# A change to a kernel

A Trainium2 kernel in Tile. Each change is traced through the code before it is run; then its result is given, and at the end why.

## The inputs

From the reference program:

~~~python
D_MODEL = 2048
BATCH = 1
SEQ = 256
DEPTH = 1
CHUNK = 64
Q_BLOCK = 128
ATT_HEADS = 4
ATT_HEAD_DIM = 128
ATT_V_DIM = 2 * ATT_HEAD_DIM
ATT_WIDTH = ATT_HEADS * ATT_V_DIM
ROPE_THETA = 10000.0
CONV_CH = D_MODEL - ATT_WIDTH
CONV_WIDTH = 31
QK_COLS = ATT_HEADS * 2 * ATT_HEAD_DIM
IN_COLS = 2 * QK_COLS + ATT_WIDTH + 2 * CONV_CH
MIX_WIDTH = ATT_WIDTH + CONV_CH
FFN_HIDDEN = int(math.ceil(8 * D_MODEL / 3 / 256) * 256)
EPS = 1e-6
LN_EPS = 1e-5
kernel_name = "hybrid_diffattn_conformerconv_block"
_drawn_inputs = setup_inputs
def setup_inputs(seed: int = 0) -> dict:
    key = jax.random.key(seed)
    ks = jax.random.split(key, 20)
    f32 = jnp.float32
    L = DEPTH
    d = ATT_HEAD_DIM
    nrm = lambda k, shape, s: jax.random.normal(k, shape, f32) * s
    return {
        "x": jax.random.normal(ks[0], (BATCH, SEQ, D_MODEL), f32),
        "norm1_g": 1.0 + nrm(ks[1], (L, D_MODEL), 0.02),
        "w_in": nrm(ks[2], (L, D_MODEL, IN_COLS), D_MODEL ** -0.5),
        "q_norm_g": 1.0 + nrm(ks[3], (L, d), 0.02),
        "k_norm_g": 1.0 + nrm(ks[4], (L, d), 0.02),
        "lambda_q1": nrm(ks[5], (L, d), 0.1),
        "lambda_k1": nrm(ks[6], (L, d), 0.1),
        "lambda_q2": nrm(ks[7], (L, d), 0.1),
        "lambda_k2": nrm(ks[8], (L, d), 0.1),
        "subln_g": 1.0 + nrm(ks[9], (L, ATT_V_DIM), 0.02),
        "conv_w": nrm(ks[10], (L, CONV_WIDTH, 1, CONV_CH), CONV_WIDTH ** -0.5),
        "conv_b": nrm(ks[11], (L, CONV_CH), 0.02),
        "conv_ln_g": 1.0 + nrm(ks[12], (L, CONV_CH), 0.02),
        "conv_ln_b": nrm(ks[13], (L, CONV_CH), 0.02),
        "w_out": nrm(ks[14], (L, MIX_WIDTH, D_MODEL), MIX_WIDTH ** -0.5),
        "norm2_g": 1.0 + nrm(ks[15], (L, D_MODEL), 0.02),
        "w_gate": nrm(ks[16], (L, D_MODEL, FFN_HIDDEN), D_MODEL ** -0.5),
        "w_up": nrm(ks[17], (L, D_MODEL, FFN_HIDDEN), D_MODEL ** -0.5),
        "w_down": nrm(ks[18], (L, FFN_HIDDEN, D_MODEL), FFN_HIDDEN ** -0.5),
    }
def setup_inputs(seed=0):
    import zlib
    import numpy as np
    out = dict(_drawn_inputs(seed))
    spreads = {}
    factors = {'norm1_g': 2.857,
     'q_norm_g': 5.88,
     'k_norm_g': 5.66,
     'lambda_k2': 3.823,
     'subln_g': 5.333,
     'conv_b': 3.369,
     'conv_ln_g': 6.362,
     'conv_ln_b': 7.004,
     'norm2_g': 4.373}
    for name, (base, spread) in spreads.items():
        noise = np.random.default_rng([zlib.crc32(name.encode()), seed]).standard_normal(out[name].shape)
        drawn = base * np.exp(spread * noise) if base else spread * noise
        out[name] = __import__('jax').numpy.asarray(drawn.astype(out[name].dtype))
    for name, factor in factors.items():
        out[name] = (out[name] * factor).astype(out[name].dtype)
    return out
~~~

## The kernel

This version passes the check below. Parts that the changes do not touch are left out, as marked.

~~~python
import bisect
import math
from collections import deque
from contextlib import ExitStack
import numpy as np
import concourse.bass as bass
import concourse.tile as tile
from concourse import mybir
from concourse.masks import make_identity
from concourse._compat import with_exitstack
F32 = mybir.dt.float32
F32R = mybir.dt.float32r
AF = mybir.ActivationFunctionType
ALU = mybir.AluOpType
AX = mybir.AxisListType
P = 128
D = 2048
S = 256
NM = S // P
CHUNK = 64
H = 4
DH = 128
E = 2 * DH
CC = 1024
NCT = CC // P
W = 31
FF = 5632
KD = D // P
N = 512
LINE = 128
EPS = 1e-6
LN_EPS = 1e-5
LAMBDA_INIT = 0.8 - 0.6 * math.exp(0.0)
THETA = 10000.0
MASKED = -3.0e38
ROWS = (("norm1_g", "g1", KD), ("norm2_g", "g2", KD), ("subln_g", "sg", 2),
        ("conv_b", "cb", NCT), ("conv_ln_g", "lg", NCT), ("conv_ln_b", "lb", NCT))
VECS = ("q_norm_g", "k_norm_g", "lambda_q1", "lambda_k1", "lambda_q2", "lambda_k2")
NR = sum(n for _, _, n in ROWS)
AT = {key: sum(n for _, _, n in ROWS[:i]) for i, (_, key, _) in enumerate(ROWS)}
NK = 2
WARM = 17
XPARTS = (range(0, 1), range(1, 2)) + tuple(range(k, k + 2) for k in range(2, 16, 2))
CONV_BLOCKS = (2, 2, 2, 2)
H_FROM = 5
AHEAD = 2
ROUND_AHEAD, MINUS_AHEAD = 3, 5
RAW_BUFS = 4
AUX = 4
MINUS_FROM = 8
LAG = (3, 2, 6)
HL_BUFS = 4
KTILE_US = 1.30
TAP_US = 0.396
CHAIN_US = 0.127
LO_US = 0.568
FGROUPS = (4, 4, 3)
HK = KD // 2
NS = 4
REST = [k for k in range(KD) if k % HK >= NS]
TWOS = [tuple(REST[i : i + 2]) for i in range(0, len(REST), 2)]
ORDER = "sgGsgGsUUsUu"
FIRST = "gugusGsUsGsU"
Q1, Q6, Q7, Q5, Q2, Q4, Q3, QX = range(8)
PRODUCTS = ((Q6, 5, 1), (Q7, 6, 2), (Q5, 4, 3), (Q1, 0, 5), (Q2, 1, 6), (Q4, 2, 0), (Q3, 3, 4))
DOWN = (dict(pairs=((1, 0), (1, 1), (2, 0)), order=("sgGsgGgsuUuUu",) * 2),
        dict(pairs=((4, 0), (4, 1), (5, 0)), order=("sgGsgGgsuUuUu",) * 2),
        dict(pairs=((8, 0), (8, 1), (9, 0)), order=("sGsGgsUUu", "sGsGGsUUu")))
RAW_AHEAD = 5
LOAD_AHEAD, DMA_AHEAD, SUMS_AHEAD, HI_AHEAD, LO_AHEAD = 9, 5, 5, 4, 3
BLOCKS = 2 * KD + 1
TO_TRANSPOSE = 5
def rope_constants():
    inv = np.float32(THETA) ** (-np.arange(0, DH, 2, dtype=np.float32) / np.float32(DH))
    ang = np.arange(S, dtype=np.float32)[:, None] * inv[None, :].astype(np.float32)
    c, s = np.cos(ang), np.sin(ang)
    return np.ascontiguousarray(
        np.stack([np.concatenate([c, c], -1), np.concatenate([-s, s], -1)], 1).astype(np.float32)
    )
@with_exitstack
def tile_block(
    ctx: ExitStack,
    tc: tile.TileContext,
    x, xt, conv_w, vecs, rope, wts, out, placed_at,
):
    nc = tc.nc
    PSUM = bass.MemoryType.PSUM
    act, dve, pool, pe, sp = nc.scalar, nc.vector, nc.gpsimd, nc.tensor, nc.sync
    const = ctx.enter_context(tc.tile_pool(name="const", bufs=1))
    wp = ctx.enter_context(tc.tile_pool(name="wp", bufs=4))
    early = ctx.enter_context(tc.tile_pool(name="early", bufs=2))
    prestack = ExitStack()
    pre = prestack.enter_context(tc.tile_pool(name="pre", bufs=2))
    once = prestack.enter_context(tc.tile_pool(name="once", bufs=1))
    small = prestack.enter_context(tc.tile_pool(name="small", bufs=4))
    acc_ps = ctx.enter_context(tc.tile_pool(name="acc", bufs=4, space=PSUM))
    aux_ps = ctx.enter_context(tc.tile_pool(name="aux", bufs=AUX, space=PSUM))
    h = [pre.tile([P, D], F32, tag=f"h{m}", name=f"h{m}", bufs=1) for m in range(NM)]
    rstd2 = [const.tile([P, 1], F32, tag=f"rstd2_{m}", name=f"rstd2_{m}") for m in range(NM)]
    ident = const.tile([P, P], F32, tag="ident", name="ident")
    make_identity(nc, ident)
    arena = [const.tile([P, BLOCKS, P], F32R, tag=f"l{x}", name=f"l{x}") for x in ("hi", "lo")]
    neghalf = once.tile([P, 8], F32, tag="neghalf", name="neghalf")
    pool.memset(neghalf, -0.5)
    def warm_up(n):
        warm = aux_ps.tile([P, N], F32, tag="aux", name="ps_warm")
        for _ in range(n):
            pe.transpose(warm[:, :P], ident, ident)
    warm_up(WARM)
    cols = once.tile([P, NR], F32, tag="cols", name="cols")
    halves_of_x = [early.tile([P, HK, S], F32, tag="wb", name="xt") for _ in range(2)]
    def x_load(ks, queue):
        i, k = divmod(ks[0], HK)
        n = len(ks)
        queue.dma_start(out=halves_of_x[i][:, k : k + n].rearrange("p k s -> p (k s)"),
                        in_=xt[:, NR + ks[0] * S : NR + (ks[0] + n) * S])
    head = pre.tile([P, NK * N], F32, tag="lod", name="head", bufs=1)[:, : NR + S]
    act.dma_start(out=head, in_=xt[:, : NR + S])
    x_load(XPARTS[1], act)
    pool.tensor_scalar(cols, head[:, :NR], 1.0, 0.0, ALU.mult, ALU.add)
    act.copy(small.tile([P, 8], F32, tag="rsq", name="first"), neghalf)
    def col(key, k):
        return cols[:, AT[key] + k : AT[key] + k + 1]
    cw = pre.tile([P, LINE * 2], F32, tag="cw", name="cw", bufs=1)[:, : NCT * W].rearrange("p (c w) -> p c w", c=NCT)
    gcs = {}
    neg_lam = once.tile([P, 1], F32, tag="neg_lam", name="neg_lam")
    rt = pre.tile([P, NM, 2, DH], F32, tag="vb", name="rt")
    gb = pre.tile([P, 2, DH], F32, tag="att", name="gb", bufs=4)
    lamv = pre.tile([P, 4, DH], F32, tag="vc", name="lamv")
    def late_loads():
        sp.dma_start(out=cw.rearrange("p c w -> p (c w)"), in_=conv_w)
        for t, v in ((gb, vecs[:2]), (lamv, vecs[2:])):
            sp.dma_start(out=t, in_=v.rearrange("(o v) d -> o v d", o=1).to_broadcast(list(t.shape)))
        sp.dma_start(out=rt, in_=rope.rearrange("(m p) c d -> p m c d", p=P))
    def late_constants():
# ... lines 136 to 142 left out
        for i, key in enumerate("qk"):
            for m in range(NM):
                t = pre.tile([P, 2, DH], F32, tag=f"gcs{key}{m}", name=f"gcs{key}{m}", bufs=1)
# ... lines 146 to 149 left out
        lp = pre.tile([P, 2, DH], F32, tag="att", name="lp", bufs=4)
        for i in range(2):
            pool.tensor_tensor(lp[:, i, :], lamv[:, 2 * i, :], lamv[:, 2 * i + 1, :], ALU.mult)
        yield from lag(4)
        dve.tensor_reduce(ls, lp, AX.X, ALU.add)
    ls = once.tile([P, 2], F32, tag="ls", name="ls")
    def negative_lambda():
        le = once.tile([P, 2], F32, tag="le", name="le")
        act.activation(le, ls, AF.Exp)
        pool.tensor_tensor(neg_lam, le[:, 1:2], le[:, 0:1], ALU.subtract)
        pool.tensor_scalar(neg_lam, neg_lam, 1.0, -LAMBDA_INIT, ALU.mult, ALU.add)
    def rsqrt_mean(dst, ss, n, eps):
        k = dst.shape[-1]
        t = small.tile([P, 8], F32, tag="rsq", name="rsq")
        pool.tensor_scalar(t[:, :k], ss, 1.0 / n, eps, ALU.mult, ALU.add)
        pool.tensor_tensor(dst, t[:, :k], neghalf[:, :k], ALU.pow)
    slot = [0]
    halves = {}
    def lhs_pair(pfx, k):
        if k % 2 == 0:
            halves[pfx] = lhs_two(pfx, k)
        return tuple(t[:, k % 2, :] for t in halves[pfx])
    def lhs_two(pfx, k):
        at = slot[0] % (KD // 2) * 4
        slot[0] += 1
        return arena_two(at)
    def arena_two(at):
        return tuple(a[:, at : at + 4].rearrange("p (k m) c -> p k (m c)", k=2) for a in arena)
    def split_scaled(pair, src, scale):
        hi, lo = pair
        act.activation(hi, src, AF.Copy, scale=scale)
        dve.scalar_tensor_tensor(lo, src, scale, hi.bitcast(F32), ALU.mult, ALU.subtract)
    running = []
    def start(gen):
        running.append(gen)
    def resume():
        for g in list(running):
            if next(g, StopIteration) is StopIteration:
                running.remove(g)
    def lag(n):
        for _ in range(n):
            yield
    held = [0]
    def room(n, hold=0):
        while held[0] + n > AUX:
            yield
        held[0] += hold
# ... lines 197 to 199 left out
    def spend(us):
        credit[0] -= us
    def run_side():
        credit[0] = min(credit[0] + KTILE_US, KTILE_US)
        while side and credit[0] > 0:
            side_step()
    def side_step():
        two = side[:2]
        turn[0] += 1
        q = two[turn[0] % len(two)]
        spend(TAP_US if len(two) > 1 else TAP_US + CHAIN_US)
        q.popleft()()
        if not q:
            side.remove(q)
    chunks = []
    before = {}
    def block(w, cols, ks, xs, done=None, bkey=None, first=True, last=True, spare=False, cuts=()):
        ks = list(ks)
        cols = [(cols, N)] if isinstance(cols, int) else cols
# ... lines 219 to 222 left out
        while i < len(ks):
            part = ks[i : i + (cuts.pop(0) if cuts else NK * N // width)]
            i += len(part)
            chunks.append(dict(w=w, k0=part[0], nk=len(part), cols=cols, width=width, xs=xs, bkey=bkey,
                               first=part[0] == ks[0] and first, last=last and i == len(ks),
                               done=done if i == len(ks) else None, spare=spare, by_dma=False,
                               load=load_chunk, round=round_chunk,
                               split=split_chunk, multiply=multiply))
    next_weight = [0]
    def weights(parts):
        n = sum(w for _, _, _, w in parts)
        src = wts[next_weight[0] : next_weight[0] + P * n].rearrange("(p n) -> p n", n=n)
        placed_at.append((next_weight[0], n, parts))
        next_weight[0] += P * n
        return src
    def load_chunk(c):
        view = lambda t: t.rearrange("p (k n) -> p k n", n=c["width"])[:, : c["nk"]]
        c["view"] = view
        if c.get("spare_raw"):
            c["raw"] = view(early.tile([P, 4 * N], F32, tag="wb", name="raw")[:, : NK * N])
        else:
            c["raw"] = view(wp.tile([P, NK * N], F32, tag="raw", name="raw", bufs=RAW_BUFS))
        ks = c["ks"] if "ks" in c else range(c["k0"], c["k0"] + c["nk"])
        c["src"] = src = weights([(c["w"], k, col, n) for k in ks for col, n in c["cols"]])
        sp.dma_start(out=c["raw"].rearrange("p k n -> p (k n)"), in_=src)
    def minus_chunk(c):
        c["lo"] = c["view"](pre.tile([P, NK * N], F32R, tag="lod", name="lod", bufs=1))
        act.activation(c["lo"], c["raw"], AF.Copy, scale=-1.0)
        pool.dma_start(out=c["lo"].rearrange("p k n -> p (k n)"), in_=c["src"].bitcast(F32R), accum_op=ALU.add)
    def round_chunk(c):
        c["hi"] = c["view"](wp.tile([P, NK * N], F32R, tag="whi", name="whi", bufs=HL_BUFS))
        act.copy(c["hi"], c["raw"])
        if c["by_dma"]:
            c["lo"] = c["view"](wp.tile([P, NK * N], F32R, tag="wlo", name="wlo", bufs=HL_BUFS))
            act.activation(c["lo"], c["raw"], AF.Copy, scale=-1.0)
            pool.dma_start(out=c["lo"].rearrange("p k n -> p (k n)"), in_=c["src"].bitcast(F32R), accum_op=ALU.add)
    def split_chunk(c):
        if "lo" not in c:
            c["lo"] = c["view"](wp.tile([P, NK * N], F32R, tag="wlo", name="wlo", bufs=HL_BUFS))
            dve.tensor_tensor(c["lo"], c["raw"], c["hi"].bitcast(F32), ALU.subtract)
            spend(LO_US * c["nk"] * c["width"] / N)
    def operand(xs, k):
        while (pair := xs(k)) is None:
            while side:
                side_step()
            resume()
        return pair
    accs = {}
    def multiply(c):
        hi, lo = c["hi"], c["lo"]
        key = c["bkey"]
        if c["first"]:
            if c["spare"]:
# ... lines 276 to 278 left out
                accs[key] = [aux_ps.tile([P, N], F32, tag="aux", name="acc") for _ in range(NM)]
            else:
                accs[key] = [acc_ps.tile([P, N], F32, tag="acc", name="acc") for _ in range(NM)]
# ... lines 282 to 284 left out
        def first_half(m, j):
            ms = slice(m * P, (m + 1) * P)
            xhi, xlo = operand(c["xs"], c["k0"] + j)
            pe.matmul(ps[m], xhi[:, ms], hi[:, j, :], start=c["first"] and j == 0, stop=False)
            pe.matmul(ps[m], xlo[:, ms], hi[:, j, :], start=False, stop=False)
        def second_half(m, j):
            ms = slice(m * P, (m + 1) * P)
            xhi, _ = operand(c["xs"], c["k0"] + j)
            pe.matmul(ps[m], xhi[:, ms], lo[:, j, :], start=False, stop=c["last"] and j == nk - 1)
# ... lines 294 to 313 left out
    def earlier(at, i, n):
        k = bisect.bisect_left(at, i) - n
        return at[k] if k >= 0 else None
    def may_load(i):
        c = chunks[i]
        if "kind" not in c:
            return False
        if "sides" in c:
            o = earlier(pair_at, i, 2)
            return "hi" in forms and (o is None or o in parted)
        o = earlier(two_at, i, RAW_BUFS)
        return o is None or o in parted or (o in rounded and chunks[o]["by_dma"])
    def load_until(n, forced=False):
        while loaded[0] < min(n, len(chunks)):
            i = loaded[0]
            if not (forced or may_load(i)):
                return
            loaded[0] += 1
            if i in before:
                before[i]()
            chunks[i]["load"](chunks[i])
    def may_sum(i):
        o = earlier(pair_at, i, 1)
        return "sides" not in chunks[i] or (loaded[0] > i and (o is None or o in parted))
    def sums_of(i):
        c = chunks[i]
        if "sides" in c and "t" not in c:
            load_until(i + 1, True)
            o = earlier(pair_at, i, 1)
            if o is not None:
                part_of(o)
            pair_sums(c)
    def minus_of(i):
        load_until(i + 1, True)
        minus_chunk(chunks[i])
    def may_round_raw(t, i):
        c = chunks[i]
        if "sides" not in c:
            return True
        o = earlier(pair_at, i, 2)
        return loaded[0] > i and o is not None and o < t
    def round_of(i):
        if i not in rounded:
            rounded.add(i)
            load_until(i + 1, True)
            sums_of(i)
            chunks[i]["round"](chunks[i])
    def part_of(i):
        if i not in parted:
            parted.add(i)
            round_of(i)
            chunks[i]["split"](chunks[i])
    def run_chunks():
        n = len(chunks)
        pair_at.extend(i for i, c in enumerate(chunks) if "sides" in c)
        two_at.extend(i for i, c in enumerate(chunks) if "kind" in c and "sides" not in c)
        at = dict(part=0, dma=0, sums=0, round=0, minus=0, raw=0)
        first = next(i for i, c in enumerate(chunks) if "kind" in c)
        def until(what, do, stop, only=lambda c: True, may=lambda i: True):
            while at[what] < min(n, stop) and may(at[what]):
                if only(chunks[at[what]]):
                    do(at[what])
                at[what] += 1
# ... lines 377 to 399 left out
    rstd1 = [once.tile([P, 1], F32, tag=f"rstd1_{m}", name=f"rstd1_{m}") for m in range(NM)]
    ss1 = [small.tile([P, D // N], F32, tag=f"ss1_{m}", name=f"ss1_{m}", bufs=1) for m in range(NM)]
    def square_sum(src, accum, **kw):
        junk = pre.tile([P, N], F32, tag="junk", name="junk", bufs=1)
        act.activation(junk[:, : src.shape[-1]], src, AF.Square, accum_out=accum, **kw)
    def h_load(i):
        m, cs = i % NM, slice(i // NM * D // 2, (i // NM + 1) * D // 2)
        sp.dma_start(out=h[m][:, cs], in_=x[m * P : (m + 1) * P, cs])
        h_loaded.append(i)
    h_loaded = []
    def x_part(ks):
        for k in ks:
            xT[k] = lhs_pair("x", k)
            src = halves_of_x[k // HK][:, k % HK] if k else head[:, NR:]
            split_scaled(xT[k], src, col("g1", k) if k > 1 else head[:, AT["g1"] + k : AT["g1"] + k + 1])
    def x_rest():
# ... lines 416 to 425 left out
        for m in range(NM):
            ss = small.tile([P, 1], F32, tag="ss1", name="ss1")
# ... lines 428 to 432 left out
    NB = N // P
    HN = N // 2
    UP = NB * (S + W - 1)
    upad = [pre.tile([P, -(-UP // LINE) * LINE], F32, tag=f"upad{b}", name=f"upad{b}", bufs=1)[:, :UP].rearrange(
# ... lines 437 to 439 left out
    y = pre.tile([P, NCT, S], F32, tag="y", name="y", bufs=1)
    def glu_done(c0, nct, ps):
# ... lines 442 to 446 left out
        for m in range(NM):
            sig.append(pre.tile([P, HN], F32, tag="p1", name="sig"))
# ... lines 449 to 451 left out
        for m in range(NM):
            u = pre.tile([P, HN], F32, tag="wt", name="u", bufs=4)
# ... lines 454 to 458 left out
        pt = aux_ps.tile([P, 2, S], F32, tag="aux", name="ps_u")
# ... lines 460 to 469 left out
    def tap(k, ct):
        src = upad[ct // NB][:, ct % NB, k : k + S]
        wk = cw[:, ct, k : k + 1]
        dve.scalar_tensor_tensor(y[:, ct, :], src, wk, y[:, ct, :], ALU.mult, ALU.add)
        if k == W - 1:
            tapped[ct // NB] += 1
            if tapped[ct // NB] == NB:
                start(conv_back(ct // NB))
    tapped = [0, 0]
    ytok = {}
    stats = [small.tile([P, 2, dve.BN_STATS_DIM], F32, tag=f"stats{m}", name=f"stats{m}", bufs=1) for m in range(NM)]
    mixc = {}
    mixa = {}
    def conv_back(b):
# ... lines 484 to 486 left out
        for m in range(NM):
            pt = aux_ps.tile([P, N], F32, tag="aux", name="ps_y")
# ... lines 489 to 504 left out
        act.activation(small.tile([P, 8], F32, tag="rsq", name="first"), neghalf, AF.Silu)
        mv = small.tile([P, NM, 2], F32, tag="mv", name="mv", bufs=1)
        for m in range(NM):
            dve.bn_aggr(mv[:, m, :], stats[m].rearrange("p a b -> p (a b)"))
        lnr = small.tile([P, NM], F32, tag="lnr", name="lnr", bufs=1)
        rsqrt_mean(lnr, mv[:, :, 1], 1.0, LN_EPS)
        lnb = small.tile([P, NM], F32, tag="lnb", name="lnb", bufs=1)
# ... lines 512 to 519 left out
        for b in range(2):
            for t in range(NB // 2):
                yield from room(1)
                pt = aux_ps.tile([P, 2, S], F32, tag="aux", name="ps_ln")
# ... lines 524 to 527 left out
                for j in range(2):
                    ct = b * NB + 2 * t + j
                    z = pre.tile([P, N], F32, tag="va", name="z")[:, :S]
                    act.activation(z, pt[:, j, :], AF.Silu, bias=col("lb", ct), scale=col("lg", ct))
                    hi = pre.tile([P, S], F32R, tag="mchi", name=f"mchi{ct}", bufs=NCT)
                    lo = pre.tile([P, S], F32R, tag="mclo", name=f"mclo{ct}", bufs=NCT)
# ... lines 534 to 538 left out
    v_sb = [pre.tile([P, H * E], F32, tag=f"v{m}", name=f"v{m}", bufs=1) for m in range(NM)]
    qkT = {key: pre.tile([P, 2 * H, S], F32, tag=f"{key}T", name=f"{key}T", bufs=1) for key in "qk"}
# ... lines 541 to 554 left out
    def qk_rows(key, b, m, ps):
        G = N // DH
        spend(1.65)
        ss = small.tile([P, G], F32, tag="ssq", name="ssq")
        for j in range(G):
            square_sum(ps[:, j * DH : (j + 1) * DH], ss[:, j : j + 1], scale=rstd1[m])
        f = small.tile([P, G], F32, tag="fq", name="fq")
        rsqrt_mean(f, ss, DH, EPS)
        pool.tensor_scalar(f, f, rstd1[m], 0.0, ALU.mult, ALU.add)
        yield from lag(LAG[0])
        qn = pre.tile([P, G, DH], F32, tag="va", name="qn")
# ... lines 566 to 568 left out
        t1 = pre.tile([P, G, DH], F32, tag="vb", name="t1")
        t2 = pre.tile([P, G, DH], F32, tag="vc", name="t2")
        tab = gcs[key, m]
        hd = DH // 2
        bc = lambda ap, n: ap.unsqueeze(1).to_broadcast([P, G, n])
        dve.tensor_tensor(t1, qn, bc(tab[:, 0, :], DH), ALU.mult)
        dve.tensor_tensor(t2[:, :, :hd], qn[:, :, hd:], bc(tab[:, 1, :hd], hd), ALU.mult)
        dve.tensor_tensor(t2[:, :, hd:], qn[:, :, :hd], bc(tab[:, 1, hd:], hd), ALU.mult)
        dve.tensor_tensor(t1, t1, t2, ALU.add)
        yield from lag(LAG[2])
        yield from room(1)
        pt = aux_ps.tile([P, G, P], F32, tag="aux", name="ps_qk")
        for j in range(G):
            pe.transpose(pt[:, j, :], t1[:, j, :], ident)
        act.copy(qkT[key][:, b * G : (b + 1) * G, m * P : (m + 1) * P], pt)
        placed.add((key, b, m))
    wTs = {}
    def attend_scores(hd):
# ... lines 587 to 589 left out
        for m in range(NM):
            L = (m + 1) * P
            sc = aux_ps.tile([P, 2, S], F32, tag="aux", name="ps_s")
# ... lines 593 to 599 left out
        for m in range(NM):
            L = (m + 1) * P
            sc = scs[m]
            dve.memset(sc[:CHUNK, :, L - CHUNK : L], MASKED)
            nmx = small.tile([P, 2], F32, tag="nmx", name="nmx")
# ... lines 605 to 608 left out
        for m in range(NM):
            L = (m + 1) * P
            pr = pre.tile([P, 2, S], F32, tag="pr", name="pr", bufs=4)
            sm = small.tile([P, 2], F32, tag="sm", name="sm")
# ... lines 613 to 620 left out
        for m in range(NM):
            r = small.tile([P, 2], F32, tag="r", name="r")
            dve.reciprocal(r, sms[m])
            a1 = small.tile([P, 1], F32, tag="a1", name="a1")
# ... lines 625 to 630 left out
        for m in range(NM):
            L = (m + 1) * P
            p1 = pre.tile([P, S], F32, tag="p1", name="p1")
# ... lines 634 to 637 left out
        for m in range(NM):
            L = (m + 1) * P
            wt = pre.tile([P, S], F32, tag="wt", name="wt", bufs=4)
            dve.scalar_tensor_tensor(wt[:, :L], prs[m][:, 0, :L], rs[m][:, 0:1], p1s[m][:, :L], ALU.mult, ALU.add)
            wts.append(wt)
        spend(0.4)
        yield from lag(4)
        yield from room(1)
        pt = aux_ps.tile([P, 3, P], F32, tag="aux", name="ps_wt")
# ... lines 647 to 649 left out
        wT = qkT["q"][:, 2 * hd : 2 * hd + 2, :].rearrange("p g s -> p (g s)")[:, : 3 * P].rearrange("p (k s) -> p k s", k=3)
        act.copy(wT, pt)
        wTs[hd] = wT
    def v_done(b, ps):
        for m in range(NM):
            act.activation(v_sb[m][:, b * N : (b + 1) * N], ps[m], AF.Copy, scale=rstd1[m])
        yield
        for hd in (2 * b, 2 * b + 1):
            start(attend_values(hd))
            yield
    def attend_values(hd):
# ... lines 661 to 666 left out
        o = aux_ps.tile([P, NM, E], F32, tag="aux", name="ps_o")
# ... lines 668 to 672 left out
        ss = small.tile([P, NM], F32, tag="sso", name="sso")
        for m in range(NM):
            square_sum(o[:, m, :], ss[:, m : m + 1])
        r = small.tile([P, NM], F32, tag="ro", name="ro")
        rsqrt_mean(r, ss, E, EPS)
        yield from lag(2)
        for m in range(NM):
            at_ = pre.tile([P, E], F32, tag="att", name="att", bufs=4)
# ... lines 681 to 685 left out
        pt = aux_ps.tile([P, 2, S], F32, tag="aux", name="ps_at")
# ... lines 687 to 689 left out
        pairs = [lhs_pair("a", 2 * hd + e) if hd >= 2 else tuple(
            pre.tile([P, S], F32R, tag=t, name=t, bufs=4) for t in ("mahi", "malo")) for e in range(2)]
        for e, (hi, _) in enumerate(pairs):
            act.activation(hi, pt[:, e, :], AF.Copy, scale=col("sg", e))
        for e, (hi, lo) in enumerate(pairs):
            dve.scalar_tensor_tensor(lo, pt[:, e, :], col("sg", e), hi.bitcast(F32), ALU.mult, ALU.subtract)
            mixa[2 * hd + e] = hi, lo
        spend(-0.9)
    hT = {}
    hn = []
    ss2 = [once.tile([P, 4], F32, tag=f"ss2_{m}", name=f"ss2_{m}") for m in range(NM)]
    def out_done(n, ps):
        cs = slice(n * N, (n + 1) * N)
        for m in range(NM):
            dve.tensor_tensor(h[m][:, cs], h[m][:, cs], ps[m], ALU.add)
        for m in range(NM):
            pool.dma_start(out=out[m * P : (m + 1) * P, cs], in_=h[m][:, cs])
# ... lines 707 to 709 left out
        for t in range(0, N // P, 2):
            k = n * (N // P) + t
            yield from room(1)
            pt = aux_ps.tile([P, 2, S], F32, tag="aux", name="ps_h")
# ... lines 714 to 716 left out
            if k % HK == 0:
                hn.append(early.tile([P, HK, S], F32, tag="wb", name="hn"))
# ... lines 719 to 721 left out
            hi, lo = lhs_two("h", k)
            act.copy(hi, rows)
            dve.tensor_tensor(lo, rows, hi.bitcast(F32), ALU.subtract)
            for i in range(2):
                hT[k + i] = (hi[:, i, :], lo[:, i, :])
            yield
        for m in range(NM):
            square_sum(h[m][:, cs], ss2[m][:, n : n + 1])
        if n == D // N - 1:
            yield
            for m in range(NM):
                ss = small.tile([P, 1], F32, tag="ssh", name="ssh")
                dve.tensor_reduce(ss, ss2[m], AX.X, ALU.add)
                rsqrt_mean(rstd2[m], ss, D, EPS)
            yield
            yield
            prestack.close()
            ffn["pool"] = fp = ctx.enter_context(tc.tile_pool(name="ffn", bufs=1))
            spare_lhs.extend(fp.tile([P, 2, 2, S], F32R, tag=f"a{x}", name=f"a{x}") for x in ("hi", "lo"))
            start(make_forms())
    ffn = {}
    actT = {}
    sil = {}
    def silu_done(ps):
        yield
        for m in range(NM):
            sil[m] = ffn["pool"].tile([P, N], F32, tag=f"sum{m}", name="sil")
            act.activation(sil[m], ps[m], AF.Silu, scale=rstd2[m])
    def up_done(j, ps):
        fp = ffn["pool"]
        aa = []
        for m in range(NM):
            a = fp.tile([P, N], F32, tag=f"sum{2 + m}", name="a")
# ... lines 755 to 759 left out
        for t in range(NB // 2):
            pts.append(acc_ps.tile([P, 2, S], F32, tag="acc", name="ps_a"))
            transpose_two(pts[t], aa, t)
        for t in range(NB // 2):
            act.copy(down[0]["at"][j, t][0], pts[t])
        yield
        for t in range(NB // 2):
            hi, lo = down[0]["at"][j, t]
            dve.tensor_tensor(lo, pts[t], hi.bitcast(F32), ALU.subtract)
            down[0]["ready"].add((j, t))
    def transpose_two(pt, aa, t):
        for i in range(2):
            for m in range(NM):
                c = (2 * t + i) * P
                pe.transpose(pt[:, i, m * P : (m + 1) * P], aa[m][:, c : c + P], ident)
    def group_of(j):
        return next((g for g in range(len(FGROUPS)) if j < sum(FGROUPS[: g + 1])), None)
    def place(g):
        pairs = DOWN[g]["pairs"]
        at = 7 * len(pairs)
        fhi, flo = (a[:, :at].rearrange("p (f q) c -> p f q c", f=7) for a in arena)
        twos = [(j, t) for j in range(sum(FGROUPS[:g]), sum(FGROUPS[: g + 1])) for t in range(2) if (j, t) not in pairs]
        free = [arena_two(i) for i in range(at, BLOCKS - 3, 4)]
        free += [tuple(a[:, i] for a in spare_lhs) for i in range(2)]
        assert len(free) >= len(twos)
        down[g] = dict(forms=(fhi, flo), pairs=pairs, twos=twos, at=dict(zip(twos, free)), ready=set())
    down = {}
    spare_lhs = []
    def transposed(j, aa):
        g = group_of(j)
        if g not in down:
            place(g)
        d = down[g]
        for t in range(N // P // 2):
            pt = aux_ps.tile([P, 2, S], F32, tag="aux", name="ps_a")
            transpose_two(pt, aa, t)
            if (j, t) in d["pairs"]:
                yield from pair_forms(j, t, pt)
            else:
                hi, lo = d["at"][j, t]
                if j == FF // N - 1:
                    a = ffn["pool"].tile([P, 2, S], F32, tag=f"sum{2 * t}", name="ac")
                    act.copy(a, pt)
                    pt = a
                act.copy(hi, pt)
                yield from lag(3)
                dve.tensor_tensor(lo, pt, hi.bitcast(F32), ALU.subtract)
            d["ready"].add((j, t))
            yield from lag(2)
    def pair_forms(j, t, pt):
        fp = ffn["pool"]
        q = down[group_of(j)]["pairs"].index((j, t))
        fhi, flo = (f[:, :, q] for f in down[group_of(j)]["forms"])
        a = fp.tile([P, 2, NM, P], F32, tag="sum0", name="af")
        act.copy(a, pt)
        a11, a21, a12, a22 = a[:, 0, 0], a[:, 0, 1], a[:, 1, 0], a[:, 1, 1]
        act.copy(fhi[:, :2], a[:, :, 0])
        act.activation(fhi[:, 2], a22, AF.Copy, scale=-1.0)
        yield from lag(2)
        f = fp.tile([P, 4, P], F32, tag="sum2", name="fs")
        dve.scalar_tensor_tensor(f[:, 1], a21, -1.0, a22, ALU.mult, ALU.subtract)
        dve.scalar_tensor_tensor(f[:, 2], f[:, 1], -1.0, a11, ALU.mult, ALU.subtract)
        dve.tensor_tensor(f[:, 3], a11, a21, ALU.subtract)
        dve.tensor_tensor(f[:, 0], a12, f[:, 2], ALU.subtract)
        dve.tensor_tensor(flo[:, :2], a[:, :, 0], fhi[:, :2].bitcast(F32), ALU.subtract)
        dve.scalar_tensor_tensor(flo[:, 2], a22, -1.0, fhi[:, 2].bitcast(F32), ALU.mult, ALU.subtract)
        yield from lag(2)
        act.copy(fhi[:, 3:], f)
        yield from lag(2)
        dve.tensor_tensor(flo[:, 3:], f, fhi[:, 3:].bitcast(F32), ALU.subtract)
    forms = {}
    def make_forms():
        fp = ffn["pool"]
        load_pair(chunks[pair_at[0]])
        rep = fp.tile([P, S], F32, tag="sum1", name="rep")
        for m in range(NM):
            act.activation(rep[:, m * P : (m + 1) * P], ident, AF.Identity, bias=rstd2[m], scale=0.0)
        yield from lag(2)
        ps = aux_ps.tile([P, N], F32, tag="aux", name="ps_r")
        for m in range(NM):
            pe.transpose(ps[:, m * P : (m + 1) * P], rep[:, m * P : (m + 1) * P], ident)
        yield
        rb = fp.tile([P, S], F32, tag="sum2", name="rb")
        act.copy(rb, ps[:, :S])
        yield
        for i in range(2):
            for k in range(0, HK, 4):
                t = hn[i][:, k : k + 4, :]
                dve.tensor_tensor(t, t, rb.unsqueeze(1).to_broadcast([P, 4, S]), ALU.mult)
                yield from lag(1 if i == 0 else 2)
        nr = HK - NS
        chi = fp.tile([P, 2 * nr, S], F32R, tag="chi", name="chi")
        clo = fp.tile([P, 2 * nr, S], F32R, tag="clo", name="clo")
        for i in range(2):
            act.copy(chi[:, i * nr : (i + 1) * nr], hn[i][:, NS:])
        yield
        pair_sums(chunks[pair_at[0]])
        yield
        for i in range(2):
            dve.tensor_tensor(clo[:, i * nr : (i + 1) * nr], hn[i][:, NS:],
                              chi[:, i * nr : (i + 1) * nr].bitcast(F32), ALU.subtract)
            yield from lag(2 - i)
        forms.update(plain={k: (chi[:, i, :], clo[:, i, :]) for i, k in enumerate(REST)})
        a11, a21 = (hn[0][:, :NS, m * P : (m + 1) * P] for m in range(NM))
        a12, a22 = (hn[1][:, :NS, m * P : (m + 1) * P] for m in range(NM))
        fhi = fp.tile([P, 7, NS, P], F32R, tag="fhi", name="fhi")
        flo = fp.tile([P, 7, NS, P], F32R, tag="flo", name="flo")
        f = fp.tile([P, 7, NS, P], F32, tag="wh", name="sums", bufs=2)[:, :4]
        dve.scalar_tensor_tensor(f[:, 1], a21, -1.0, a22, ALU.mult, ALU.subtract)
        dve.scalar_tensor_tensor(f[:, 2], f[:, 1], -1.0, a11, ALU.mult, ALU.subtract)
        act.copy(fhi[:, 0], a11)
        act.copy(fhi[:, 1], a12)
        act.activation(fhi[:, 2], a22, AF.Copy, scale=-1.0)
        yield from lag(2)
        dve.tensor_tensor(f[:, 3], a11, a21, ALU.subtract)
        dve.tensor_tensor(f[:, 0], a12, f[:, 2], ALU.subtract)
        yield
        for i, a in ((0, a11), (1, a12)):
            dve.tensor_tensor(flo[:, i], a, fhi[:, i].bitcast(F32), ALU.subtract)
        yield
        act.copy(fhi[:, 3:], f)
        round_raw(chunks[pair_at[0]])
        dve.scalar_tensor_tensor(flo[:, 2], a22, -1.0, fhi[:, 2].bitcast(F32), ALU.mult, ALU.subtract)
        yield from lag(2)
        dve.tensor_tensor(flo[:, 3:], f, fhi[:, 3:].bitcast(F32), ALU.subtract)
        forms.update(hi=fhi, lo=flo)
    def load_pair(c):
        if "b" in c:
            return
        queue = sp
        if c is chunks[pair_at[0]]:
            c["b"] = ffn["pool"].tile([P, 7, N], F32, tag="wl", name="wb0", bufs=2)[:, :4]
            queue = pool
        else:
            c["b"] = early.tile([P, 4, N], F32, tag="wb", name="wb")
        src = weights([(w, k, col, N) for w, col in c["sides"] for k in c["ks"]])
        queue.dma_start(out=c["b"].rearrange("p k n -> p (k n)"), in_=src)
    def pair_sums(c):
        b = c["b"]
        c["t"] = t = ffn["pool"].tile([P, 4, N], F32, tag="wt", name="wt")
        dve.tensor_tensor(t[:, 2:4], b[:, 1:3], b[:, 0:1].to_broadcast([P, 2, N]), ALU.subtract)
        dve.tensor_tensor(t[:, 1], b[:, 1], t[:, 3], ALU.add)
        dve.tensor_tensor(t[:, 0], t[:, 1], b[:, 3], ALU.subtract)
    def round_raw(c):
        if "hi" not in c:
            c["hi"] = ffn["pool"].tile([P, 7, N], F32R, tag="wh", name="wh", bufs=2)
            act.copy(c["hi"][:, 4:], c["b"][:, 1:])
    def round_pair(c):
        round_raw(c)
        act.copy(c["hi"][:, :4], c["t"])
    def split_pair(c):
        c["lo"] = ffn["pool"].tile([P, 7, N], F32R, tag="wl", name="wl", bufs=2)
        dve.tensor_tensor(c["lo"][:, 4:], c["b"][:, 1:], c["hi"][:, 4:].bitcast(F32), ALU.subtract)
        dve.tensor_tensor(c["lo"][:, :4], c["t"], c["hi"][:, :4].bitcast(F32), ALU.subtract)
    def sum_bank(c, i):
        sums = c["sums"]
        if i not in sums:
            tag, pool_ = ("acc", acc_ps) if i < 4 else ("aux", aux_ps)
            sums[i] = pool_.tile([P, N], F32, tag=tag, name=f"q{i}")
        return sums[i]
    def multiply_pair(c):
        while not c["ready"](c):
            resume()
        (fhi, flo), p = c["forms"](), c["p"]
        products = PRODUCTS[3:4] + PRODUCTS[:3] + PRODUCTS[4:] if c["done"] else PRODUCTS
        for n, (q, f, w) in enumerate(products):
            ps = sum_bank(c, q)
            first, last = c["first"].get(q), c["last"].get(q)
            pe.matmul(ps, fhi[:, f, p, :], c["hi"][:, w], start=bool(first), stop=False)
            pe.matmul(ps, flo[:, f, p, :], c["hi"][:, w], start=False, stop=False)
            pe.matmul(ps, fhi[:, f, p, :], c["lo"][:, w], start=False, stop=bool(last))
            if n == 0 and c["done"]:
                halfway["w1"] = ffn["pool"].tile([P, N], F32, tag="sum0", name="sum0")
                act.copy(halfway["w1"], ps)
            if n in (1, 3, 5):
                resume()
# ... lines 936 to 938 left out
    def multiply_two(c):
        while not c["ready"](c):
            resume()
        hi, lo, plain = c["hi"], c["lo"], c["plain"](c)
        qs = (Q3, QX) if c["kind"] == "u" else (Q2, Q4)
        def first_half(m, i):
            ms = slice(m * P, (m + 1) * P)
            ps = sum_bank(c, qs[m])
            pe.matmul(ps, plain[i][0][:, ms], hi[:, i, :], start=i == 0 and bool(c["first"].get(qs[m])), stop=False)
            pe.matmul(ps, plain[i][1][:, ms], hi[:, i, :], start=False, stop=False)
        def second_half(m, i):
            ms = slice(m * P, (m + 1) * P)
            pe.matmul(sum_bank(c, qs[m]), plain[i][0][:, ms], lo[:, i, :], start=False,
                      stop=i == 1 and bool(c["last"].get(qs[m])))
        if c is chunks[-1]:
# ... lines 954 to 969 left out
        if c["done"]:
            start(c["done"](c["sums"]))
    def fast_block(order, side_u, side_g, pairs, twos, **kw):
        units, sums = [], {}
        left = dict(s=list(pairs), g=list(twos), u=list(twos))
        for unit in order:
            kind = unit.lower()
            p, ks = left[kind].pop(0)
            c = dict(kind=kind, sums=sums, done=None, first={}, last={}, p=p, ks=ks, by_dma=unit.isupper(), **kw)
            if kind == "s":
                c.update(sides=(side_u, side_g), load=load_pair, round=round_pair, split=split_pair,
                         multiply=multiply_pair, uses=[q for q, _, _ in PRODUCTS])
            else:
                w, col = side_g if kind == "g" else side_u
                c.update(w=w, nk=2, width=N, cols=[(col, N)], load=load_chunk, round=round_chunk, split=split_chunk,
                         multiply=multiply_two, uses=(Q3, QX) if kind == "u" else (Q2, Q4))
            units.append(c)
        assert not any(left.values())
        for q in range(8):
            users = [c for c in units if q in c["uses"]]
            users[0]["first"][q] = users[-1]["last"][q] = True
        chunks.extend(units)
        return units
    def gate_up_block(j, order):
        units = fast_block(order, ("w_up", j * N), ("w_gate", j * N), [(k, (k, k + HK)) for k in range(NS)],
                           [(None, ks) for ks in TWOS], ready=lambda c: "hi" in forms,
                           forms=lambda: (forms["hi"], forms["lo"]),
                           plain=lambda c: [forms["plain"][k] for k in c["ks"]])
        [c for c in units if c["kind"] == "s"][-1]["done"] = products_done
        units[-1].update(done=lambda sums: block_done(j, sums), prompt=True)
    def down_block(g, n):
        last = g == len(FGROUPS) - 1 and n == D // N - 2
        ks = lambda jt: (jt[0] * (N // P) + 2 * jt[1], jt[0] * (N // P) + 2 * jt[1] + 1)
        pairs = DOWN[g]["pairs"]
        twos = [(j, t) for j in range(sum(FGROUPS[:g]), sum(FGROUPS[: g + 1])) for t in range(2) if (j, t) not in pairs]
        units = fast_block(DOWN[g]["order"][n // 2], ("w_down", n * N), ("w_down", (n + 1) * N),
                           [(q, ks(jt)) for q, jt in enumerate(pairs)], [(jt, ks(jt)) for jt in twos],
                           ready=lambda c: g in down and (pairs[c["p"]] if c["kind"] == "s" else c["p"]) in down[g]["ready"],
                           forms=lambda: down[g]["forms"],
                           plain=lambda c: [tuple(t[:, i, :] for t in down[g]["at"][c["p"]]) for i in range(2)])
        s = [c for c in units if c["kind"] == "s"][-1]
        s["done"] = lambda sums: down_products(n, sums, last)
        units[-1].update(done=lambda sums: down_done(n, sums, last), prompt=True)
    halfway = {}
    def bank_sums(q):
        fp = ffn["pool"]
        w1 = halfway.pop("w1")
        u2, u3, w4 = (fp.tile([P, N], F32, tag=f"sum{i}", name=f"sum{i}") for i in range(1, 4))
        dve.tensor_tensor(u2, q[Q6], w1, ALU.add)
        dve.tensor_tensor(u3, q[Q7], u2, ALU.add)
        dve.tensor_tensor(w4, q[Q5], u3, ALU.add)
        dve.tensor_tensor(u2, q[Q5], u2, ALU.add)
        dve.tensor_tensor(w1, q[Q2], w1, ALU.add)
        dve.tensor_tensor(u3, q[Q4], u3, ALU.add)
        halfway.update(g=(w1, u3), u=(u2, w4))
    def products_done(q):
        bank_sums(q)
        for t in halfway["g"]:
            act.activation(t, t, AF.Silu)
        yield
    def block_done(j, q):
        while "g" not in halfway:
            yield
        g, u = halfway.pop("g"), halfway.pop("u")
        for m, i in enumerate((Q3, QX)):
            dve.tensor_tensor(u[m], q[i], u[m], ALU.add)
        for m in range(NM):
            dve.tensor_tensor(u[m], u[m], g[m], ALU.mult)
        yield from lag(TO_TRANSPOSE)
        yield from transposed(j, u)
    def add_to_out(m, n, t):
        pool.dma_start(out=out[m * P : (m + 1) * P, n * N : (n + 1) * N], in_=t, accum_op=ALU.add)
    def down_products(n, q, last):
        so_far = None
        if last:
            so_far = ffn["pool"].tile([P, 4, N], F32, tag="wt", name="so_far")[:, :NM]
            pool.dma_start(out=so_far, in_=out[:, n * N : (n + 1) * N].rearrange("(m p) n -> p m n", p=P))
        bank_sums(q)
        for m in range(NM):
            add_to_out(m, n + 1, halfway["g"][m])
        yield
        if last:
            for m in range(NM):
                dve.tensor_tensor(halfway["u"][m], halfway["u"][m], so_far[:, m], ALU.add)
        halfway["added"] = True
    def down_done(n, q, last):
        while "added" not in halfway:
            yield
# ... lines 1058 to 1061 left out
        w = N // parts
        for m, i in enumerate((Q3, QX)):
            for part in range(parts):
                ws = slice(part * w, (part + 1) * w)
                dve.tensor_tensor(u[m][:, ws], q[i][:, ws], u[m][:, ws], ALU.add)
                if last:
                    sp.dma_start(out=out[m * P : (m + 1) * P, n * N + part * w : n * N + (part + 1) * w], in_=u[m][:, ws])
# ... lines 1069 to 1073 left out
    QC, KC, VC, AC, GC = 0, 1024, 2048, 3072, 4096
# ... lines 1075 to 1077 left out
    for nct in CONV_BLOCKS:
        block("w_in", [(GC + c0 * P, nct * P), (AC + c0 * P, nct * P)], range(KD), fx,
              lambda ps, c0=c0, nct=nct: glu_done(c0, nct, ps),
              cuts=[len(p) for p in XPARTS] if c0 == 0 else ())
        c0 += nct
    for b in range(2):
        block("w_in", KC + b * N, range(KD), fx, lambda ps, b=b: qk_done("k", b, ps))
        block("w_in", QC + b * N, range(KD), fx, lambda ps, b=b: qk_done("q", b, ps))
    for b in range(2):
        block("w_in", VC + b * N, range(KD), fx, lambda ps, b=b: v_done(b, ps))
    for ks, first, last in ((range(0, 4), True, False), (range(4, 6), False, False), (range(6, 8), False, False),
                            (range(8, 16), False, True)):
        for n in range(3):
            block("w_out", n * N, ks, fm, (lambda ps, n=n: out_done(n, ps)) if last else None,
# ... lines 1092 to 1097 left out
    for g, nb in enumerate(FGROUPS):
        for j in range(j0, j0 + nb):
            if j:
                gate_up_block(j, FIRST if j == 1 else ORDER)
                continue
            block("w_gate", j * N, range(KD), fh, silu_done)
            block("w_up", j * N, range(KD), fh, lambda ps, j=j: up_done(j, ps))
            chunks[-1]["prompt"] = True
        for n in range(0, D // N, 2):
# ... lines 1107 to 1109 left out
        before[c] = lambda part=part: x_load(part, sp)
    before[0] = lambda: (x_part(XPARTS[0]), start(x_rest()))
    for i in range(2 * NM):
        x_first = before.get(H_FROM + i, lambda: None)
        before[H_FROM + i] = lambda i=i, x_first=x_first: (x_first(), h_load(i))
    before[len(XPARTS) + 1] = lambda: start(late_constants())
    run_chunks()
_FLAT = {"x": (S, D)}
_WEIGHTS = {"w_in": (D, 5120), "w_out": (D, D), "w_gate": (D, FF), "w_up": (D, FF), "w_down": (FF, D)}
def kernel(**inputs):
    import concourse.bacc as _bacc
    from concourse.bass_utils import run_bass_kernel_spmd as _run
    nc = _bacc.Bacc("TRN2", target_bir_lowering=False, num_devices=1, dynamic_dma_scratch_size=2048)
    arrays, args = {}, []
    given = {name: np.asarray(inputs[name]).reshape(shape) for name, shape in _FLAT.items()}
    given["xt"] = given["x"].reshape(S, KD, P).transpose(2, 1, 0).reshape(P, KD * S)
    given["conv_w"] = np.asarray(inputs["conv_w"]).reshape(W, NCT, P).transpose(2, 1, 0).reshape(P, NCT * W)
    gains = np.concatenate([np.asarray(inputs[name]).reshape(n, P) for name, _, n in ROWS]).T
    given["xt"] = np.concatenate([gains, given["xt"]], axis=1)
    given["vecs"] = np.concatenate([np.asarray(inputs[name]).reshape(1, DH) for name in VECS])
    given["rope"] = rope_constants()
    total = sum(a * b for a, b in _WEIGHTS.values())
    flat = np.empty(total, np.float32)
    given["wts"] = flat
    for name, a in given.items():
        a = np.ascontiguousarray(a)
        arrays[f"in_{name}_dram"] = a
        args.append(nc.dram_tensor(f"in_{name}_dram", a.shape, mybir.dt.from_np(a.dtype), kind="ExternalInput").ap())
    args.append(nc.dram_tensor("out_0_dram", (S, D), F32, kind="ExternalOutput").ap())
    placed_at = []
    with tile.TileContext(nc) as tc, tc.manual_schedule():
        tile_block(tc, *args, placed_at)
    ws = {name: np.asarray(inputs[name], dtype=np.float32).reshape(shape) for name, shape in _WEIGHTS.items()}
    assert sum(P * n for _, n, _ in placed_at) == total
    for o, n, parts in placed_at:
        tiles = [ws[w][k * P : (k + 1) * P, col : col + c] for w, k, col, c in parts]
        flat[o : o + P * n] = np.concatenate(tiles, axis=1).ravel()
    r = _run(nc, [arrays], core_ids=[0])
    return np.asarray(r.results[0]["out_0_dram"]).reshape(1, S, D)
~~~

## The check

Each version is built for the chip and then run in the instruction-level simulator with its race detector on. The run must end, and the outputs must be finite and agree with the reference within bounds. A version can fail by a data race, a semaphore race, a deadlock, NaN or inf, wrong values, a read of memory that it has not written, or a refusal by the build. The simulator fills memory that was never written with NaN and refuses most reads of bytes that still belong to an earlier tile. Tile gives a tile its slot at its first write; tiles of one tag take their slots in the order in which the code first writes them, while other ready work may be reordered; a deadlock over slots is found when the kernel is built.

## Change 1, to the kernel above

~~~diff
--- before.py
+++ after.py
@@ -62,13 +62,14 @@
 ORDER = "sgGsgGsUUsUu"
 FIRST = "gugusGsUsGsU"
 Q1, Q6, Q7, Q5, Q2, Q4, Q3, QX = range(8)
-PRODUCTS = ((Q6, 5, 1), (Q7, 6, 2), (Q5, 4, 3), (Q1, 0, 5), (Q2, 1, 6), (Q4, 2, 0), (Q3, 3, 4))
-DOWN = (dict(pairs=((1, 0), (1, 1), (2, 0)), order=("sgGsgGgsuUuUu",) * 2),
-        dict(pairs=((4, 0), (4, 1), (5, 0)), order=("sgGsgGgsuUuUu",) * 2),
-        dict(pairs=((8, 0), (8, 1), (9, 0)), order=("sGsGgsUUu", "sGsGGsUUu")))
+PRODUCTS = ((Q6, 5, 0), (Q7, 6, 1), (Q5, 4, 2), (Q1, 0, 5), (Q2, 1, 6), (Q4, 2, 3), (Q3, 3, 4))
+DOWN = (dict(pairs=((1, 0), (1, 1), (2, 0), (2, 1)), order=("sgGsgGsuUsUu",) * 2),
+        dict(pairs=((4, 0), (4, 1), (5, 0), (5, 1)), order=("sgGsgGsuUsUu",) * 2),
+        dict(pairs=((8, 0), (8, 1), (9, 0), (10, 0)), order=("sGsUsgsu", "sGsgssUu")))
 RAW_AHEAD = 5
 LOAD_AHEAD, DMA_AHEAD, SUMS_AHEAD, HI_AHEAD, LO_AHEAD = 9, 5, 5, 4, 3
-BLOCKS = 2 * KD + 1
+BLOCKS = 2 * KD
+SPARE = 3
 TO_TRANSPOSE = 5
 def rope_constants():
     inv = np.float32(THETA) ** (-np.arange(0, DH, 2, dtype=np.float32) / np.float32(DH))
@@ -737,7 +738,7 @@
             yield
             prestack.close()
             ffn["pool"] = fp = ctx.enter_context(tc.tile_pool(name="ffn", bufs=1))
-            spare_lhs.extend(fp.tile([P, 2, 2, S], F32R, tag=f"a{x}", name=f"a{x}") for x in ("hi", "lo"))
+            spare_lhs.extend(fp.tile([P, SPARE, 2, S], F32R, tag=f"a{x}", name=f"a{x}") for x in ("hi", "lo"))
             start(make_forms())
     ffn = {}
     actT = {}
@@ -780,7 +781,7 @@
         fhi, flo = (a[:, :at].rearrange("p (f q) c -> p f q c", f=7) for a in arena)
         twos = [(j, t) for j in range(sum(FGROUPS[:g]), sum(FGROUPS[: g + 1])) for t in range(2) if (j, t) not in pairs]
         free = [arena_two(i) for i in range(at, BLOCKS - 3, 4)]
-        free += [tuple(a[:, i] for a in spare_lhs) for i in range(2)]
+        free += [tuple(a[:, i] for a in spare_lhs) for i in range(SPARE)]
         assert len(free) >= len(twos)
         down[g] = dict(forms=(fhi, flo), pairs=pairs, twos=twos, at=dict(zip(twos, free)), ready=set())
     down = {}
@@ -896,21 +897,22 @@
         queue.dma_start(out=c["b"].rearrange("p k n -> p (k n)"), in_=src)
     def pair_sums(c):
         b = c["b"]
-        c["t"] = t = ffn["pool"].tile([P, 4, N], F32, tag="wt", name="wt")
-        dve.tensor_tensor(t[:, 2:4], b[:, 1:3], b[:, 0:1].to_broadcast([P, 2, N]), ALU.subtract)
-        dve.tensor_tensor(t[:, 1], b[:, 1], t[:, 3], ALU.add)
-        dve.tensor_tensor(t[:, 0], t[:, 1], b[:, 3], ALU.subtract)
+        c["t"] = t = ffn["pool"].tile([P, 3, N], F32, tag="wt", name="wt")
+        dve.tensor_tensor(t[:, 1:3], b[:, 1:3], b[:, 0:1].to_broadcast([P, 2, N]), ALU.subtract)
+        dve.tensor_tensor(t[:, 0], b[:, 1], t[:, 2], ALU.add)
+        dve.tensor_tensor(b[:, 0], t[:, 0], b[:, 3], ALU.subtract)
     def round_raw(c):
         if "hi" not in c:
             c["hi"] = ffn["pool"].tile([P, 7, N], F32R, tag="wh", name="wh", bufs=2)
             act.copy(c["hi"][:, 4:], c["b"][:, 1:])
     def round_pair(c):
         round_raw(c)
-        act.copy(c["hi"][:, :4], c["t"])
+        act.copy(c["hi"][:, :3], c["t"])
+        act.copy(c["hi"][:, 3], c["b"][:, 0])
     def split_pair(c):
         c["lo"] = ffn["pool"].tile([P, 7, N], F32R, tag="wl", name="wl", bufs=2)
-        dve.tensor_tensor(c["lo"][:, 4:], c["b"][:, 1:], c["hi"][:, 4:].bitcast(F32), ALU.subtract)
-        dve.tensor_tensor(c["lo"][:, :4], c["t"], c["hi"][:, :4].bitcast(F32), ALU.subtract)
+        dve.tensor_tensor(c["lo"][:, :3], c["t"], c["hi"][:, :3].bitcast(F32), ALU.subtract)
+        dve.tensor_tensor(c["lo"][:, 3:], c["b"], c["hi"][:, 3:].bitcast(F32), ALU.subtract)
     def sum_bank(c, i):
         sums = c["sums"]
         if i not in sums:
@@ -1042,7 +1044,7 @@
     def down_products(n, q, last):
         so_far = None
         if last:
-            so_far = ffn["pool"].tile([P, 4, N], F32, tag="wt", name="so_far")[:, :NM]
+            so_far = ffn["pool"].tile([P, 3, N], F32, tag="wt", name="so_far")[:, :NM]
             pool.dma_start(out=so_far, in_=out[:, n * N : (n + 1) * N].rearrange("(m p) n -> p m n", p=P))
         bank_sums(q)
         for m in range(NM):
@@ -1119,7 +1121,7 @@
 def kernel(**inputs):
     import concourse.bacc as _bacc
     from concourse.bass_utils import run_bass_kernel_spmd as _run
-    nc = _bacc.Bacc("TRN2", target_bir_lowering=False, num_devices=1, dynamic_dma_scratch_size=2048)
+    nc = _bacc.Bacc("TRN2", target_bir_lowering=False, num_devices=1, dynamic_dma_scratch_size=1024)
     arrays, args = {}, []
     given = {name: np.asarray(inputs[name]).reshape(shape) for name, shape in _FLAT.items()}
     given["xt"] = given["x"].reshape(S, KD, P).transpose(2, 1, 0).reshape(P, KD * S)
~~~

### Trace

1. The hunks, in order.
- Constants: weight indices in `PRODUCTS` permuted; `DOWN` gets four pairs a group and new orders; `BLOCKS` 33 to 32 (`arena`); `SPARE = 3`.
- `out_done`: tags `ahi`, `alo` grow from 2 to 3 twos.
- `place`: `free` takes three spare twos.
- `pair_sums`, `round_pair`, `split_pair`: tag `wt` shrinks to 3 rows, the fourth sum goes into `b[:, 0]`, one more ScalarE copy, and `lo[:, 3:]` reads all of `b`.
- `down_products`: `so_far` is `[P, 3, N]`.
- `kernel`: `dynamic_dma_scratch_size` 2048 to 1024.

2. Do the indices follow the sums? Old rows of `hi`: 0 = b1+b2-b0-b3, 1 = b1+b2-b0, 2 = b1-b0, 3 = b2-b0, 4..6 = b1..b3. New rows: 0 = b1+b2-b0, 1 = b1-b0, 2 = b2-b0, 3 = `b[:, 0]` = b1+b2-b0-b3, 4..6 unchanged. The map is 1→0, 2→1, 3→2, 0→3. Q6 1→0, Q7 2→1, Q5 3→2, Q4 0→3; Q1, Q2, Q3 keep 5, 6, 4. All seven agree, and `PRODUCTS[3:4]` is still Q1.

3. Is b0 overwritten too early? `t[:, 1:3]` is the only reader of the old b0 and precedes the write in `pair_sums`. `round_raw` reads only `b[:, 1:]`. `round_of` calls `sums_of(i)` before `round`, so `hi[:, 3]` copies the sum. For the first pair, `make_forms` calls `pair_sums` before `forms.update(hi=...)`, and `sums_of` skips on `"t" not in c`, so the sums are not formed twice. In `split_pair`, `lo[:, 3:]` and `b` are both `[P, 4, N]`, row against row. The tile `b` is a tracked pool tile, so Tile supplies these waits. Operands are all SBUF from partition 0.

4. The new `act.copy(c["hi"][:, 3], c["b"][:, 0])` follows the copy of `t` on ScalarE and writes a disjoint row of `hi`. It waits on the third VectorE sum, which the old copy of `t[:, 0]` also needed. `b` already lived until `split_pair`, and its slot is still held only until then. The first pair's `b` has one of the two `wl` slots and its `lo` takes the other, as before.

5. Do the orders consume their lists? Groups 0 and 1 hold 8 (j, t), so 4 pairs and 4 twos. "sgGsgGsuUsUu" has s at 0, 3, 6, 9, g at 1, 2, 4, 5, u at 7, 8, 10, 11: 4, 4, 4. Group 2 holds 6: 4 pairs and twos (9,1), (10,1). "sGsUsgsu" and "sGsgssUu" each give 4, 2, 2. `assert not any(left.values())` holds.

6. Are banks read only after their last matmul? `down_products` fires on the last s and reads Q2 and Q4, so every g must precede it. Last g against last s: 5 < 9, 5 < 6, 3 < 5. The last unit is u in all three, and `down_done` reads Q3 and QX there. A u before the last s (Q3 begun by s at 0, QX begun by the first u) already occurs in `ORDER`, and `first`/`last` are computed from `uses`, one bank for each q.

7. Arena layout. `at = 28`; `range(28, 29, 4)` gives one two at blocks 28..31, inside 32. With three spares `free` has 4, enough for 4 twos. `lhs_two` reaches at most 7·4+3 = 31. Forms are `f*4 + q`, 0..27.

8. Does the layout overwrite operands still to be read? Group 0's `place` must precede the use of `down[0]["at"][0, t]` in `up_done(0)`; that call is left out. Twos are (0,0), (0,1), (3,0), (3,1), mapped to arena 28..31, spare 0, 1, 2. The old map put (0,0) at 21..24 and (0,1) at 25..28. The arena then holds `hT` from `lhs_two("h", k)`, eight calls over blocks 0..31, read by the gate and up blocks of j = 0. `up_done(0)` is the `done` of the last up chunk, so those reads are written earlier, and Tile orders the write after them. Pair forms begin at j = 1. For group 1, `place(1)` runs in `transposed(4, ...)`, after a whole gate-up block that follows the down blocks of group 0. No live operand is lost.

9. Stale reads in the arena? Each s unit waits on `pairs[c["p"]] ... in down[g]["ready"]`, set after `pair_forms` writes all seven forms for that q. Each g or u waits on its own (j, t).

10. The new pair (10,0) belongs to the last j. Down block n = 0 starts while `block_done(10)` is running. Order "sGsUsgsu": s(8,0), G(9,1), s(8,1), U(9,1), s(9,0), g(10,1), s(10,0), u(10,1). The s units take Q2, Q4, Q3 from `aux`, and U takes QX, the fourth `aux` slot. `transposed(10)` needs `aux` tiles without calling `room`. Can it starve?

11. Count it. In the gate-up block of j = 10 the four `aux` slots hold Q2, Q4 (freed by `bank_sums`) and Q3, QX (freed by the adds in `block_done`). After `lag(5)` comes pt for t = 0. Each s gives at least three `resume()` calls. The first s writes Q2 after resumes at n = 1, 3, Q4 at n = 5, Q3 at n = 6. So pt0 arrives near the second s, with three slots held: it takes the fourth. `pair_forms` reads pt only in `act.copy(a, pt)`, which frees it at once. It then yields 6 times, and `lag(2)` adds 2, before pt1.

12. From pt0 near the second s to U there are only that s's remaining resumes plus those of `run_chunks` and `multiply_two`, which are left out. If U writes QX before pt1 is first written, Q2, Q4, Q3, QX fill `AUX = 4`. Then pt1 waits for a slot, freed only by `bank_sums` after s(10,0), which stands on TensorE behind g(10,1), which needs (10,1) from pt1. That would be a cycle. pt1 needs about 5+1+6+2 = 14 resumes after the done; s, G, s supply 6 printed ones. The remaining 8 would have to come from unseen lines over three units. The old orders placed every U after g(10,1) and the last s.

13. How dense are the unseen resumes? With `"prompt"` one or two more come at once; one for each chunk adds 3; two to four in G bring the total to 12 to 15. This borders on 14 and cannot be settled. The printed lines alone give 6, short of 14, and no printed line holds U back: its `ready` (9,1) was set long before.

14. Space. `arena` loses 2·512 B, `wt` 2048 B, the scratch 1024; `ahi`, `alo` gain 2·2048 B. Net 4096-1024-2048-1024 = 0. Whether 1024 suffices for the Pool queue's descriptors, the Trainium skill does not say; it warns of hangs from descriptor overflow. The Pool DMAs keep their shapes.

15. Tags `sum0`, `sum2`: `af` and `fs` for (10,0) follow `g[0]` and `u3`, both read in `block_done` earlier. `ac` for t = 1 takes `sum2` after `fs` is read at the end of `pair_forms`. `sum0` returns as `w1` only at the last s. No cycle there.

16. Weighing. Values, shapes, space and arena reuse close. The open faults are the `aux` cycle of step 12, which the build would find first, and the smaller scratch. The printed resumes do not reach pt1 before U takes the fourth slot, so a deadlock at build is the likelier end, with a pass possible if the unseen lines resume more often.

Verdict before the run: it deadlocks (chance of passing: 45 in 100).

### Result

The version deadlocked.

~~~text
DeadlockException: Deadlock detected!
Tile ps_a_8501 (needed by I-8502, InstMatmult from kernel.py::775) is waiting for a slot of tag 'aux' of pool 'aux' (bufs=4); all of that tag's slots are held by q4_8376, q5_8380, q6_8384, q7_8472.
Tile wh_8491 (needed by I-8492, InstTensorCopy from kernel.py::907) is waiting for a slot of tag 'wh' (without tag= or offset=, a tile's tag is its name) of pool 'ffn' (bufs=2); all of that tag's slots are held by wh_8356, wh_8424.
Tile wb_8532 (needed by I-8533, InstDMACopy from kernel.py::897) is waiting for a slot of tag 'wb' (without tag= or offset=, a tile's tag is its name) of pool 'early' (bufs=2); all of that tag's slots are held by wb_8397, wb_8466.
If the tiles on a line above must be live at the same time, raise bufs= for their tag or give some of them another tag.
  line 1142, in kernel: with tile.TileContext(nc) as tc, tc.manual_schedule():
~~~

## Trying a fix

Step 12 found this: `ps_a_8501` is the second transpose tile for j = 10, and q4, q5, q6 and `q7_8472` are Q2, Q4, Q3 and the QX that U opened too early. `wh_8491` and `wb_8532` likely wait behind it. QX must open after g(10,1).

~~~diff
--- before.py
+++ after.py
@@ -66,5 +66,5 @@
 DOWN = (dict(pairs=((1, 0), (1, 1), (2, 0), (2, 1)), order=("sgGsgGsuUsUu",) * 2),
         dict(pairs=((4, 0), (4, 1), (5, 0), (5, 1)), order=("sgGsgGsuUsUu",) * 2),
-        dict(pairs=((8, 0), (8, 1), (9, 0), (10, 0)), order=("sGsUsgsu", "sGsgssUu")))
+        dict(pairs=((8, 0), (8, 1), (9, 0), (10, 0)), order=("sGsgsUsu", "sGsgssUu")))
 RAW_AHEAD = 5
 LOAD_AHEAD, DMA_AHEAD, SUMS_AHEAD, HI_AHEAD, LO_AHEAD = 9, 5, 5, 4, 3
~~~

The unit g(10,1) now stands fourth and resumes until its operand is ready, so the second `ps_a` takes the fourth `aux` slot before U opens QX. Every s keeps its place, and the counts stay 4, 2 and 2 with the last g before the last s. Later deadlocks over `wh` or `wl`, and the 1024-byte scratch, were hidden by this fault and remain the risks; a pass is likelier. Chance of passing: 73 in 100.

The patched version passed the check.

The patched version passed: the run confirms that U after g(10,1) ends the deadlock, though nothing ran on a chip. The patch cures the fault for the check and moves U from the fourth unit to the sixth, still before the last s. "QX must open after g(10,1)" is too strong: it has to open only after the second `ps_a` is first written. That `ps_a_8501` is this second tile was a guess. The scratch of 1024 was not tested alone.

## Why change 1 failed

The rule comes from the message and the code: a tile waits while all slots of its tag are held, and here the holders are freed only by work behind the waiting tile. `transposed` asks for its `ps_a` without a `room` call, and `sum_bank` opens its banks without one, so only the order in which these tiles are first written keeps a slot free. In the earlier orders "sGsGgsUUu" and "sGsGGsUUu" every g and s precedes the first u, so QX was written after both transposes of j = 10.

On a chip. The build stops while the instructions are being ordered, so no program exists and nothing reaches a chip.

The trace in hindsight. Step 12 decided it; the message does not say which of the two `ps_a` tiles of j = 10 waits. The result settles the open count of steps 12 and 13 for the check: QX holds its slot while a `ps_a` waits. Step 13's "12 to 15" was a guess at left-out lines of `run_chunks` and `multiply_two`; step 8 rested on the unseen `place` call for group 0, and step 11's placing of pt0 on unseen resumes. The patched version keeps the scratch of 1024, the arena layout and the new sums, and passes with them, which bears out steps 2, 3 and 7 for the check and shows that the space of step 14 fits; the scratch on a chip is not run.

To carry over. When a change reorders units whose accumulators share a PSUM tag with a transient tile, count the slots held at each unit. Where those slots are freed only by work behind a unit that depends on the transient tile, check that the last slot is not taken before that tile is first written.
